# A change to a kernel

A Trainium2 kernel in Tile. Each change is traced through the code before it is run; then its result is given, and at the end why.

## The inputs

From the reference program:

~~~python
D_MODEL = 1024
BATCH = 1
SEQ = 1024
DEPTH = 1
DEC_BATCH = 8
DEC_SEQ = 4
PAST_LEN = 8192
PAGE_SIZE = 128
A_WIDTH = D_MODEL // 2
A_GROUPS = 4
A_GROUP_DIM = A_WIDTH // A_GROUPS
CHUNK = 128
B_HEADS = 8
HEAD_DIM = 64
B_WIDTH = B_HEADS * HEAD_DIM
KV_HEADS = 2
GQA = B_HEADS // KV_HEADS
BLOCK = 64
N_SELECT = 16
WINDOW = 512
CMP_HIDDEN = HEAD_DIM
N_KV_SLOTS = 6
N_PAGED_SLOTS = 4
QBLOCK = 128
D_FF = ((8 * D_MODEL // 3) + 127) // 128 * 128
CONV_W = 3
EPS = 1e-6
NEG = -1e30
FORCE_SCORE = 1e4
PAD_POS = -(2 ** 30)
KV_COLS = N_KV_SLOTS * KV_HEADS * HEAD_DIM
IN_COLS = 2 * A_WIDTH + B_WIDTH + KV_COLS + 3 * B_HEADS + 2 * D_MODEL
SPLIT_IDX = (2 * A_WIDTH, 2 * A_WIDTH + B_WIDTH, 2 * A_WIDTH + B_WIDTH + KV_COLS,
             2 * A_WIDTH + B_WIDTH + KV_COLS + 3 * B_HEADS)
kernel_name = "hybrid_gmlp_nsa_convffn_adaln_step"
~~~

The reference program's inputs, by name, type and shape:

~~~text
x_prompt: float32 [1, 1024, 1024]
x_sample: float32 [8, 4, 1024]
cache_kv: float32 [1, 640, 128, 4, 2, 64]
state_kv_win: float32 [1, 8, 512, 2, 2, 64]
state_ffn_conv: float32 [1, 8, 2, 5632]
page_table: int32 [8, 64]
c_prompt: float32 [1, 1024]
c_sample: float32 [8, 1024]
w_ada: float32 [1, 1024, 6144]
b_ada: float32 [1, 6144]
g_norm1: float32 [1, 1024]
w_in: float32 [1, 1024, 4376]
ln_v_g: float32 [1, 512]
ln_v_b: float32 [1, 512]
w_spatial: float32 [1, 4, 128, 128]
b_spatial: float32 [1, 4, 128]
cmp_pe: float32 [1, 2, 64, 64]
cmp_w1: float32 [1, 2, 64, 64, 64]
cmp_b1: float32 [1, 2, 64]
cmp_w2: float32 [1, 2, 64, 64]
cmp_b2: float32 [1, 2, 64]
w_branch_a: float32 [1, 512, 1024]
w_branch_b: float32 [1, 512, 1024]
w_out: float32 [1, 1024, 1024]
g_norm2: float32 [1, 1024]
w_up: float32 [1, 1024, 5632]
w_conv: float32 [1, 3, 5632]
b_conv: float32 [1, 5632]
w_down: float32 [1, 2816, 1024]
g_final: float32 [1024]
~~~

## The kernel

This version passes the check below. Parts that the changes do not touch are left out, as marked.

~~~python
from contextlib import ExitStack
import concourse.bass as bass
import concourse.tile as tile
from concourse import mybir
F32 = mybir.dt.float32
F32R = mybir.dt.float32r
BF = mybir.dt.bfloat16
I32 = mybir.dt.int32
AF = mybir.ActivationFunctionType
OP = mybir.AluOpType
AX = mybir.AxisListType
PSUM = bass.MemoryType.PSUM
R = 1056
NP = 1024
CH = ((0, 384), (384, 768), (768, 1056))
HR, HB = 528, 264
HQ = 304
# ... lines 18 to 20 left out
US = 2265
S2, S3 = 4, 2
EARLY = 8
TILES = (4, 5, 1, 6, 0, 7, 2, 3)
# ... lines 25 to 29 left out
class TP:
# ... lines 31 to 33 left out
    def __call__(self, shape, dt=F32, tag=None, bufs=None):
        TP.count += 1
        kw = {"name": f"t{TP.count}"}
        if tag is not None:
            kw["tag"] = tag
            kw["bufs"] = bufs
        return self.pool.tile(shape, dt, **kw)
    def release(self):
        self.pool.release()
def step_kernel(tc, A):
# ... lines 44 to 53 left out
    def behind(ins):
        queue = ExitStack()
        for i in ins:
            queue.enter_context(tc.issue_after(i.ins))
        return queue
    def new_pool(name, side=None):
        kw = {} if side is None else {"side": side}
        return TP(tc.alloc_tile_pool(name=name, bufs=1, reuse_waits="tile", **kw))
    dram = TP(tc.alloc_tile_pool(name="dram", bufs=1, space=bass.MemoryType.DRAM))
    def psum_pool(n):
        return TP(tc.alloc_tile_pool(name=f"psum{n}", bufs=1, reuse_waits="tile", space=PSUM))
    psum = psum_pool(0)
    def pA():
        return psum([128, 512], F32, "A", 4)
# ... lines 68 to 75 left out
    C = new_pool("consts")
    C2 = new_pool("consts2", "right")
    S = new_pool("slots")
    NS = 24
    def slot(dt=F32):
        return S([128, R], dt, "S", NS)
    ident = C([128, 128])
    pool.memset(ident, 1.0)
    pool.affine_select(out=ident, in_=ident, pattern=[[-1, 128]], compare_op=OP.is_equal,
                       fill=0.0, base=0, channel_multiplier=1)
    identb = C2([128, 128], BF)
# ... lines 87 to 89 left out
    maskb = C2([128, 256], BF)
    pool.memset(maskb, 0.0)
    pool.affine_select(out=maskb[:, 0:128], in_=maskb[:, 0:128], pattern=[[1, 128]],
                       compare_op=OP.is_gt, fill=NEG, base=0, channel_multiplier=-1)
    pool.affine_select(out=maskb[:, 128:256], in_=maskb[:, 128:256], pattern=[[-1, 128]],
                       compare_op=OP.is_ge, fill=NEG, base=0, channel_multiplier=1)
    rep = C2([128, 128])
    pool.memset(rep, 0.0)
    for kk in range(-3, 4):
        pool.affine_select(out=rep, in_=rep, pattern=[[-1, 128]], compare_op=OP.not_equal,
                           fill=1.0, base=32 * kk, channel_multiplier=1)
    cg4 = C2([128, 4])
# ... lines 102 to 104 left out
    cmp01 = C2([128, 8, 16], BF)
    pool.memset(cmp01, 1.0)
    pool.affine_select(out=cmp01, in_=cmp01, pattern=[[128, 8], [-64, 16]], compare_op=OP.is_ge,
                       fill=0.0, base=1 - 64, channel_multiplier=1)
    cmpadd = C2([128, 8, 16], BF)
    dve.tensor_scalar(cmpadd, cmp01, -1.0, -NEG, op0=OP.add, op1=OP.mult)
    tmpi = new_pool("ints", "right")
    pi = tmpi([128, 1], I32)
    pool.iota(pi, pattern=[[0, 1]], base=0, channel_multiplier=1)
    ci = tmpi([128, 128], I32)
    pool.iota(ci, pattern=[[1, 128]], base=0, channel_multiplier=0)
# ... lines 116 to 130 left out
    grp = C2([128, 128])
# ... lines 132 to 134 left out
    new_win = C2([128, 2, 32], BF)
# ... lines 136 to 140 left out
    new_sel = C2([128, 8, 32], BF)
# ... lines 142 to 146 left out
    old_win = C2([128, 4])
# ... lines 148 to 153 left out
    bt_sel = C2([128, 2, 128])
# ... lines 155 to 158 left out
    head01 = C2([128, 8])
    c_raw = col(0, 127)
    dve.tensor_scalar(head01, c_raw[:, 0:8], p_head, None, op0=OP.is_equal)
    tri32 = C2([128, 32])
# ... lines 163 to 166 left out
    tmpi.release()
    W = new_pool("weights", "right")
    wq, RAWS = sync, 4
    R1 = new_pool("r1", "right")
    R0 = new_pool("r0")
    hblk = R1([32, 2, 64])
    pool.memset(hblk, 1.0)
    pool.affine_select(out=hblk, in_=hblk, pattern=[[-16, 2], [0, 64]], compare_op=OP.is_ge,
                       fill=0.0, base=0, channel_multiplier=1)
    pool.affine_select(out=hblk, in_=hblk, pattern=[[16, 2], [0, 64]], compare_op=OP.is_ge,
                       fill=0.0, base=15, channel_multiplier=-1)
    cT = R0([128, 8, 9])
    sync.dma_start(cT, A["cT"])
    X = R0([128, 8, R])
    xs = [X[:, k] for k in range(8)]
    def x_load(c):
        a, b = CH[c]
# ... lines 184 to 187 left out
    bada = C2([128, 48])
# ... lines 189 to 191 left out
    sc = C2([128, 8, 32])
# ... lines 193 to 198 left out
    WP = 524
    def ada_load(ch, raw, per, queue):
        tiles = []
        for p0 in range(0, 8, per):
            t = raw()
            queue.dma_start(t, A["w_ada"][ch][:, p0 * 512:(p0 + per) * 512])
            tiles.append(t)
        return tiles
    def ada_chunk(ch, tiles, per, own, bank, bank2):
        ps = bank()
        for h in range(2):
            for g in range(4):
                k = 4 * h + g
                mm(ps[32 * g:32 * g + 32], sc[:, k], tiles[k // per][:, (k % per) * 512:(k % per + 1) * 512],
                   h == 0, h == 1)
        modev = own()
        yield act.copy(modev, ps)
# ... lines 216 to 254 left out
    def newton_rsqrt(v, n):
# ... lines 256 to 261 left out
        roots.append(dve.scalar_tensor_tensor(y, t, 1.5, y, op0=OP.add, op1=OP.mult))
# ... lines 263 to 270 left out
    def split(t, hi, lo):
        act.copy(hi, t)
        dve.tensor_tensor(lo, t, hi.bitcast(F32), op=OP.subtract)
    RB = R0([128, R])
    def x_stats(c):
        a, b = CH[c]
# ... lines 277 to 284 left out
    def x_mult(c):
        a, b = CH[c]
        for k in range(8):
            (pool if k % 3 == 2 else dve).tensor_tensor(xs[k][:, a:b], xs[k][:, a:b], RB[:, a:b], op=OP.mult)
    def wload(src, n):
        raw = W([128, WP], F32, "raw", RAWS)[:, 0:n]
        wq.dma_start(raw, src)
        hi = W([128, WP], F32R, "hi", 4)[:, 0:n]
        lo = W([128, WP], F32R, "lo", 4)[:, 0:n]
        split(raw, hi, lo)
        return hi, lo
    def rows_weights(ch):
        return [wload(A["w_rows"][ch][:, p0 * 262:(p0 + 2) * 262], 524) for p0 in range(0, 8, 2)]
    half = lambda: slot()[:, 0:1024]
    early = {ch: ada_load(ch, half, 2, sync) for ch in (0, 2, 1, 3)}
    wr = rows_weights(2)
    x_stats(0)
    for n, ch in enumerate((0, 2, 1, 3)):
        if n < 2:
            x_stats(n + 1)
        for _ in ada_chunk(ch, early[ch], 2, lambda: slot()[:, 0:512], pU, pT):
            pass
        if n == 1:
            with behind(roots[-1:]):
                for c in range(3):
                    x_mult(c)
    ptab = C2([8, 64], I32)
    act.dma_start(ptab, A["pt"])
    dve.tensor_scalar(ptab, ptab, 0, 639, op0=OP.max, op1=OP.min)
    w1s = [slot() for _ in range(4)]
# ... lines 315 to 318 left out
    w2 = C2([128, 2, 64])
# ... lines 320 to 322 left out
    b1 = C2([128, 1])
    act.dma_start(b1, A["b1"])
    b2k = C2([128, 1])
    for h in range(2):
        act.dma_start(b2k[64 * h:64 * h + 64], A["b2"][0:64])
    b2v = C2([128, 2, 64])
# ... lines 329 to 332 left out
    hh = [slot(F32R) for _ in range(8)]
    hl = [slot(F32R) for _ in range(8)]
    def h_tile(k, a, b):
# ... lines 336 to 345 left out
        hi = act.copy(hh[k][:, a:b], t)
        return hi, (pool if k % 3 == 2 else dve).tensor_tensor(hl[k][:, a:b], t, hh[k][:, a:b].bitcast(F32),
                                                                 op=OP.subtract)
    def weights_t(src, K):
        hi, lo = [], []
        for p0 in range(0, K, 4):
            n = min(4, K - p0)
            a, b = wload(src[:, p0 * 128:(p0 + n) * 128], n * 128)
            for i in range(n):
                hi.append(a[:, i * 128:(i + 1) * 128])
                lo.append(b[:, i * 128:(i + 1) * 128])
        return hi, lo
    def products(w, xh, xl, a, b, evac, behind=(), bank=pA):
        ps = bank()[:, 0:b - a]
        K = len(xh)
        for k in reversed(range(K)):
            with ExitStack() as queue:
                for step, ins in behind:
                    if K - 1 - k >= step:
# ... lines 365 to 369 left out
    def dense(src, K, xh, xl, evac, load_weights=weights_t):
        w = load_weights(src, K)
        for a, b in CH:
# ... lines 373 to 376 left out
    G = C2([128, 9, 24])
    vs_new = C2([128, 256])
    dve.memset(vs_new, 0.0)
    def rows(ch, steps=[(tt, k) for tt in range(9) for k in range(8)]):
        hi, lo = [], []
        for a, b in wr:
            for i in range(2):
                hi.append(a[:, i * 262:(i + 1) * 262])
                lo.append(b[:, i * 262:(i + 1) * 262])
        banks = {}
        for tt, k in steps:
            n = 128 if tt < 8 else 32
            c0 = tt * 128
            x0 = min(c0, R - 128)
            if k == 0:
                banks[tt] = pA()[:, 0:262]
            ps = banks[tt]
            mm(ps, hh[k][:, x0:x0 + 128], hi[k], k == 0, False)
            mm(ps, hh[k][:, x0:x0 + 128], lo[k], False, False)
            mm(ps, hl[k][:, x0:x0 + 128], hi[k], False, k == 7)
# ... lines 397 to 410 left out
            pool.dma_start(A["o_rows"][ch - 2][c0:c0 + n], rk)
# ... lines 412 to 422 left out
    KC, VC = slot(), slot()
# ... lines 424 to 427 left out
    b1t = C2([128, 1])
    pages, starts, freed = ([], [], []), [], {}
    def load_pages(items, after=None, share=(1, 4, 6), depth=2):
        for n in range(0, len(items), 4):
            i = items[n][2]
# ... lines 433 to 437 left out
                return nc.values_load_multi_w_load_instructions(
                    ptab[i // 64:i // 64 + 1, i % 64:i % 64 + 4], engines=[kind],
                    min_val=0, max_val=639, skip_runtime_bounds_check_because="the table was clamped on chip")[1]
            with ExitStack() as order:
                if len(before) >= depth:
                    order.enter_context(tc.issue_after(before[-depth].ins))
                if own and after is not None:
                    order.enter_context(tc.issue_after(after.ins))
                rs = load()
            for (dst, src, _), r in zip(items[n:n + 4], rs):
                d = queue.dma_start(dst, src[bass.ds(r, 1)].rearrange("g p c -> p (g c)"))
            before.append(d)
            starts.append(d)
    hidden = []
    paged = {}
    def compress_load(n):
        b, half = n // 2, n % 2
# ... lines 455 to 461 stand in the diff
            compress_load(n)
        st, home = paged.pop(n)
        ps = pU()
        for d in range(32):
            for s in range(2):
                m = mm(ps[64 * s:64 * s + 64, 0:128], w1(d, s),
                       st[:, :, s * 128 + 4 * d:s * 128 + 4 * d + 4], d == 0, d == 31)
            if d == 0 and hidden:
                compress_end(m)
        return n, ps, home
    def compress_act(n, ps, home):
        g = small(128, "pa", 3).rearrange("p (h c) -> p h c", h=2) if n == 15 else PG([128, 2, 64], F32, "g", 1)
        freed[home] = act.activation(g.rearrange("p h n -> p n h"), ps[:, 0:128].rearrange("p (n h) -> p n h", h=2),
                                     AF.Gelu_apprx_tanh, bias=b1t)
        hidden.append((n, g))
    def compress_end(m=None, bank=None):
        n, g = hidden.pop()
        b, half = n // 2, n % 2
        q0 = 64 * half
        pt = (bank or (pT if n >= 14 else pU))()
        with behind([m] if m else []):
            for h in range(2):
                mm(pt[64 * h:64 * h + 64, 0:64], w2[:, 0], g[:, h], True, True)
            for h in range(2):
                mm(pt[q0:q0 + 64, 64 + 64 * h:128 + 64 * h], g[:, h], w2[:, 1], True, True)
        with tc.high_priority() if n >= 14 else ExitStack():
            dve.tensor_scalar(kc_of(b)[:, 64 * half:64 * half + 64], pt[:, 0:64], b2k, None, op0=OP.add)
# ... lines 489 to 494 left out
    for c in range(3):
        with behind(last):
            for k in range(8):
                last = h_tile(k, *CH[c])
        rows(2, [(tt, k) for h in (range(4), range(4, 8)) for tt in range(3 * c, 3 * c + 3) for k in h])
    R0.release()
    PG = new_pool("pages")
    with behind(last):
# ... lines 503 to 505 left out
    first = compress(0)
    kcb = C2([128, 2, 16])
    dve.memset(kcb, 0.0)
    vcb = C2([128, 4, 128])
    dve.memset(vcb, 0.0)
    ps = pU()
# ... lines 512 to 531 left out
    compress_act(*first)
    compress_load(1)
    R1.release()
    RV = new_pool("rv", "right")
    RV2 = new_pool("rv2", "right")
# ... lines 537 to 544 left out
    pool.affine_select(out=wsp, in_=wsp, pattern=[[0, 4], [1, 128]], compare_op=OP.is_ge,
                       fill=0.0, base=0, channel_multiplier=-1)
# ... lines 547 to 557 left out
    def step(n):
        compress_act(*compress(n))
        if n < 15:
            compress_load(n + 1)
    rows(0)
    wr = rows_weights(1)
    step(1)
    rows(1)
    step(2)
# ... lines 567 to 570 left out
        st = RV2([128, 6], F32, "bn", 2)[0:n]
        dve.bn_stats(st, vn[tt])
        dve.bn_aggr(mv[0:n, tt], st)
    vv = C2([128, 9])
# ... lines 575 to 587 left out
    sig_d = dram([16, 128, R])
    stored = []
    ya_d = dram([4, 128, R])
    for j in range(4):
        u = slot()
        dense(A["w_t"][j], 8, hh, hl,
# ... lines 594 to 603 left out
                                  bsp[:, j, None, :].to_broadcast([128, 4, 128]), op=OP.add)
            else:
                mm(ps[:, 0:32], vn[8][:, 128 * j:128 * j + 128], wsps[:, j].rearrange("p b t -> p (b t)"), True, True)
                dve.tensor_tensor(tmp[:, 0:32].rearrange("p (b t) -> p b t", t=4),
                                  ps[:, 0:32].rearrange("p (b t) -> p b t", t=4),
                                  bsp[:, j, None, 0:4].to_broadcast([128, 8, 4]), op=OP.add)
            uc = u[:, 512 * s:512 * s + w]
            pool.tensor_tensor(uc, uc, tmp[:, 0:w], op=OP.mult)
        pool.dma_start(ya_d[j], u)
        if j % 2 == 0:
# ... lines 614 to 621 stand in the diff
    dve.memset(QB, 0.0)
    k_new = C2([128, 2, 32])
    GR = C2([128, 2, 3])
    GS = C2([128, 8])
    MB = C2([128, 8, 32])
    YCW = C2([128, 2, 128])
    def small(w, tag, bufs):
        return C2([128, w], F32, tag, bufs)
    def blocks(gr, bank):
        pt = bank()
        mm(pt[:, 0:24], bt_sel[0:32, gr], G[0:32, 8], True, True)
        gt = small(24, "sm24", 1).rearrange("p (a h) -> p a h", h=8)
        dve.tensor_tensor(gt, pt[:, 0:24].rearrange("p (b h) -> p b h", h=8),
                          head01[:, None, :].to_broadcast([128, 3, 8]), op=OP.mult)
        dve.tensor_reduce(GR[:, gr], gt, axis=AX.X, op=OP.add)
        g4 = small(4, "pg", 1)
        dve.tensor_scalar(g4, cg4, GR[:, gr, 1:2], None, op0=OP.mult)
        ps = bank()
        for i in range(4):
            b = 4 * gr + i
            mm(ps[32 * i:32 * i + 32, 0:128], QB[:, b].rearrange("p h t g -> p (h t g)"), kc_of(b), True, True)
        nm = small(1, "ps", 3)
        dve.tensor_reduce(nm, ps[:, 0:128], axis=AX.X, op=OP.max, negate=True)
        p = small(128, "pa", 3)
        su = small(1, "ps", 3)
        act.activation(p, ps[:, 0:128], AF.Exp, bias=nm, accum_out=su)
        r = small(1, "ps", 3)
# ... lines 649 to 651 left out
        yield US * 6
# ... lines 653 to 657 left out
        MA = small(128, "pa", 3)
# ... lines 659 to 661 left out
        m8 = small(8, "m8", 2)
        dve.max(m8, wk)
        dve.match_replace(wk, m8, wk, -1.0)
        m8 = small(8, "m8", 2)
# ... lines 666 to 671 left out
        pct = small(128, "pa", 3)
        act.copy(pct, pt[:, 0:128])
        yield US * 8
# ... lines 675 to 681 left out
        for i in range(4):
            mm(po[32 * i:32 * i + 32, 0:128], pct[:, 32 * i:32 * i + 32], vc_of(4 * gr + i), True, True)
        oc = small(128, "pa", 3)
        dve.tensor_scalar(oc, po[:, 0:128], GR[:, gr, 0:1], None, op0=OP.mult)
        yield US * 2.5
        pt = bank()
        mm(pt[:, 0:128], oc, ident, True, True)
        dve.tensor_copy(YCW[:, gr], pt[:, 0:128])
    first_blocks = blocks(0, pU)
    quarter = lambda ts, k0, c: [tuple(t[:, c:c + HQ] for t in (hh[k], hl[k])) for k in range(k0, k0 + 4)]
# ... lines 692 to 710 stand in the diff
        dve.tensor_tensor(f1, f0, h11, op=OP.add)
        dve.tensor_tensor(f1, f1, l11, op=OP.add)
        parts_into(f1, *T2[k])
        pool.tensor_tensor(e, h21, f1, op=OP.subtract)
        pool.tensor_tensor(e, e, l21, op=OP.add)
# ... lines 716 to 722 stand in the diff
            pool.tensor_tensor(d, l12, l11, op=OP.subtract)
            dve.tensor_tensor(g, h12, h11, op=OP.subtract)
# ... lines 725 to 731 stand in the diff
        for k in range(4):
            hi, lo = x[k]
            mm(ps, w[0][k], hi, first and k == 0, False, not (first and last))
# ... lines 735 to 749 stand in the diff
        add = lambda o, x, y: dve.tensor_tensor(o, x, y, op=OP.add)
        s1, s2 = sum_tile(0), sum_tile(1)
        pool.tensor_tensor(s1, a21, a22, op=OP.add)
        pool.tensor_tensor(s2, s1, a11, op=OP.subtract)
        w = weight_parts(a11)
        quarter_products(w, rest[0:4], plain[0], True, False)
        quarter_products(w, B11, X, True, True)
        act.copy(g[:, first], X)
        w = weight_parts(a12)
        quarter_products(w, rest[4:8], plain[0], False, True)
        quarter_products(w, B21, X, False, True)
# ... lines 761 to 773 stand in the diff
        s3, s4 = a21, a12
        pool.tensor_tensor(s3, a11, a21, op=OP.subtract)
        pool.tensor_tensor(s4, a12, s2, op=OP.subtract)
        yield
        if closing:
            w = weight_parts(a22)
            quarter_products(w, rest[4:8], plain[1], False, True)
            ev(g[:, third], plain[1])
            Y = pA()[:, 0:HQ]
            quarter_products(w, T4, Y, True, True)
            quarter_products(weight_parts(s1), B12, Z, True, True)
            ev(g[:, second], Z)
            quarter_products(weight_parts(s4), B22, Z, False, True)
            ev(t[:, second], Z)
            w = weight_parts(s2), weight_parts(s3)
            quarter_products(w[0], T2, S, True, True)
            for o in (t, g):
                add(o[:, second], g[:, first], o[:, second])
            add(t[:, second], S, t[:, second])
            quarter_products(w[1], T3, S, False, True)
            add(g[:, first], Y, g[:, first])
            add(g[:, second], S, g[:, second])
# ... lines 796 to 804 stand in the diff
        add(g[:, second], Z, g[:, second])
        w = weight_parts(a22)
# ... lines 807 to 815 stand in the diff
        yield t, g
    def gate(o, x):
        act.activation(o, x, AF.Tanh, scale=0.5)
    def scaled(o, x):
        act.mul(o, x, 0.125)
    def copied(o, x):
        if o is not x:
            act.copy(o, x)
    def query(j, q):
        for h in range(2):
            dve.tensor_copy(QB[64 * h:64 * h + 64, :, h, :, j],
                            q[64 * h:64 * h + 64, NP:R].rearrange("p (b t) -> p b t", t=4))
        pool.dma_start(q_d[j], q)
    def merge_gate(j, sg):
        dve.tensor_scalar(sg, sg, 0.5, 0.5, op0=OP.mult, op1=OP.add)
        stored.append(pool.dma_start(sig_d[j], sg))
    kr_of = []
    def key(j, kr):
        kr_of.append(kr)
        dve.tensor_copy(k_new[:, j], kr[:, NP:R])
        pool.dma_start(A["o_k"][j], kr)
# ... lines 837 to 865 stand in the diff
    KH, KL = [], []
    def key_tiles(j):
        k0, k1 = slot(F32R), slot(F32R)
        l0, l1 = slot(F32R), KX([128, NP], F32R) if j else slot(F32R)
        f = kr_of[j][:, 0:NP]
        for h, k, l in ((0, k0, l0), (1, k1, l1)):
            own, other = slice(64 * h, 64 * h + 64), slice(64 - 64 * h, 128 - 64 * h)
            act.copy(k[own, 0:NP], f[own])
            act.copy(k[other, 0:NP], f[own])
            dve.tensor_tensor(l[own, 0:NP], f[own], k[own, 0:NP].bitcast(F32), op=OP.subtract)
            dve.tensor_copy(l[other, 0:NP], l[own, 0:NP].bitcast(F32))
        KH.append((k0, k1))
        KL.append((l0, l1))
    def queries(i, l, qf=None):
        c0 = 128 * i
        qs = slot(F32R)
        if qf is None:
            dve.tensor_copy(qs[0:1, 0:1], l[0:1, 0:1].bitcast(F32))
        for j in range(4):
            q = qf[:, 128 * j:128 * j + 128] if qf is not None else qt[j][:, c0:c0 + 128]
            for h in range(2):
                own, other = slice(64 * h, 64 * h + 64), slice(64 - 64 * h, 128 - 64 * h)
                c = (4 * h + j) * 128
                act.copy(qs[own, c:c + 128], q[own])
# ... lines 890 to 897 stand in the diff
    PG.release()
    TR.release()
    W.release()
    KX = new_pool("kx", "right")
# ... lines 902 to 913 stand in the diff
    uses = []
    def page_buffer():
        n = len(uses)
        uses.append(None)
        assert n < 4 or uses[n - 4] is not None
        st = R3S([128, 4, 4, 256], F32, f"st{n % 4}", 1)
        return n, st, uses[n - 4] if n >= 4 else None
    YS = R3([128, 8, 32])
    near = {}
    def near_scores(gr):
        use, st, _ = page_buffer()
        st = st.rearrange("p a b c -> p (a b c)")
# ... lines 926 to 930 left out
        ps = pM()
# ... lines 932 to 960 left out
    def near_values(gr):
# ... lines 962 to 970 left out
        yield US * 2.5
# ... lines 972 to 981 left out
        use, st, after = page_buffer()
# ... lines 983 to 992 left out
        ps = pM()
# ... lines 994 to 1012 left out
    def sel_values(n, use, st, pst):
# ... lines 1014 to 1023 left out
        sel_state[b][2].append(o)
    def sel_merge(b):
# ... lines 1026 to 1030 left out
        yield US * 3
# ... lines 1032 to 1041 left out
        yield US * 4.5
# ... lines 1043 to 1051 left out
        yield US * 5
# ... lines 1053 to 1056 left out
    def ada_late():
        ch = next(ada_next)
        use, st, _ = page_buffer()
        st = st.rearrange("p a b c -> p (a b c)")
# ... lines 1061 to 1063 left out
        uses[use] = next(part)
        return part
    def v_of(kt, branch, h):
        c0 = (kt % 4) * 256 + branch * 128 + 64 * h
        return VV[kt // 4][:, c0:c0 + 64]
    tile_of = {}
    def qtile(i):
        tile_of[i] = [q_first if i == TILES[0] else queries(i, KL[1][0]), None]
        yield US * 0
        c0 = 128 * i
        ps = pM()
        for j in range(4):
            q = qf[:, 128 * j:128 * j + 128] if i == TILES[0] else qt[j][:, c0:c0 + 128]
# ... lines 1077 to 1092 left out
        yield US * 7
# ... lines 1094 to 1098 left out
    units = [(i, j) for i in TILES for j in range(4)]
    state = {}
    def span_of(i, branch):
        first = max(0, i - 4) if branch else 0
        return first, i + 1 - first
    def scores(n, branch, heads):
# ... lines 1105 to 1107 left out
        first, nk = span_of(i, branch)
        ps = pD()
        L = 128 * nk
        w = L if len(heads) == 2 else L // 2
        for c in range(2):
            h = heads[c % len(heads)]
            hd = 4 * h + j
            k0 = 128 * first + (0 if len(heads) == 2 else c * w)
# ... lines 1116 to 1124 left out
        P = slot()
# ... lines 1126 to 1143 left out
    def turn(n):
# ... lines 1145 to 1159 left out
        groups, rest = [], []
        for branch in range(2):
            nk = span_of(i, branch)[1]
            for k in range(0, nk, 4):
                w = min(4, nk - k)
                for h in range(2):
                    if w < 3:
                        rest.append((branch, h, k, w))
                    else:
                        groups.append([(branch, h, k, w)])
        while rest:
            take = []
            while rest and sum(p[3] for p in take) + rest[0][3] <= 4:
                take.append(rest.pop(0))
            groups.append(take)
# ... lines 1175 to 1183 left out
    def values(n):
# ... lines 1185 to 1192 left out
        for branch in range(2):
            first, nk = span_of(i, branch)
            for k in range(nk):
                for h in range(2):
                    mm(po[64 * h:64 * h + 64, 128 + 128 * branch:256 + 128 * branch], v_of(first + k, branch, h),
# ... lines 1198 to 1201 left out
        pool.tensor_tensor(qt[j][:, 128 * i:128 * i + 128], o[:, 0:128], o[:, 128:256], op=OP.add)
    pending = []
    def later(steps, wait):
        pending.append([spent[0] + wait, steps])
    def advance(p):
        wait = next(p[1], None)
# ... lines 1208 to 1215 left out
    def deal():
        nonlocal m
        one_more()
        if begin is not None and m < 33 and spent[0] >= max(begin + m * every, turned_at[0] + US * 1.2 if m else 0):
# ... lines 1220 to 1223 left out
    held, turned, turned_at = {}, {}, [0]
    def sel_step(m):
        if m:
# ... lines 1227 to 1230 left out
            if m % 4 == 0:
                later(sel_merge(m // 4 - 1), US * 2.5)
        if m < 32:
            held[m] = sel_scores(m)
            turned_at[0] = float("inf")
            def turning():
                turned[m] = sel_turn(m, held[m][2])
                turned_at[0] = spent[0]
                yield from ()
            later(turning(), US * 3)
    UNIT, SEL = 1504, 6400
    every = UNIT * sum(i + 2 + min(i + 1, 5) for i, _ in units[2:]) // 32 + SEL
    begin, m = None, 0
    ya, ah, al = [], [], []
    def ya_load():
        for i in (0, 2):
            use, st, _ = page_buffer()
            st = st.rearrange("p a b c -> p (a b c)")[:, 0:2 * R].rearrange("p (j r) -> p j r", r=R)
# ... lines 1249 to 1251 left out
        use, st, _ = page_buffer()
        st = st.rearrange("p a b c -> p (a b c)").rearrange("p (m c) -> p m c", c=512)
        sync.dma_start(st, A["w_ba"].rearrange("m p c -> p m c"))
        return st
    def ya_split(j):
        a, l = slot(F32R), slot(F32R)
        split(ya[j], a, l)
        ah.append(a)
        al.append(l)
    def near_turning(gr):
        near_turn(gr)
        yield from ()
    def step(n):
        nonlocal begin, wba
        ds, gs = attend(n), turn(n - 1)
        if n % 4 == 2 and n + 2 < len(units):
            later(qtile(units[n + 2][0]), 0)
        if ds:
            deal()
            ds.pop(0)()
        deal()
        if n >= 2:
            while tile_of[units[n - 2][0]][1] is None:
                hurry()
            values(n - 2)
        if gs:
            norm(n - 1)
        if n == 2:
            begin = spent[0]
        if n in (2, 6):
            near_scores(n // 4)
            later(near_turning(n // 4), US * 4.5)
        if n in (3, 7):
            later(near_values(n // 4), 0)
            one_more()
        rounds = max((len(gs) + 1) // 2, len(ds), 1)
        if n % 4 == 1 and n < 32:
            later(ada_late(), US * 2.5)
        if n >= len(units):
            for j in range(4)[2 * (n - len(units)):2 * (n - len(units)) + 2]:
                ya_split(j)
        for r in range(rounds):
            for _ in range(2):
                deal()
                if gs:
                    gs.pop(0)()
            deal()
            if ds:
                ds.pop(0)()
        if n == 0:
            while hidden:
                hurry()
            later(blocks(1, pM), 0)
        if n == len(units) - 1:
            wba = ya_load()
    wba = None
    with tc.manual_schedule(engines={mybir.EngineType.PE}):
        later(qtile(TILES[0]), 0)
        one_more()
# ... lines 1311 to 1317 stand in the diff
            m += 1
            sel_step(m - 1)
        ma = []
        def branch_a(m, bank):
            w = slot(F32R)
            split(wba[:, m], w[:, 0:512], w[:, 512:1024])
            w = [[w[:, c + 128 * k:c + 128 * k + 128] for k in range(4)] for c in (0, 512)]
            t = slot()
            dve.tensor_copy(t[0:1, 0:1], al[3].bitcast(F32)[0:1, R - 1:R])
            sync.dma_start(t, sig_d[m])
            for a, b in CH:
# ... lines 1329 to 1332 left out
            ma.append(t)
# ... lines 1334 to 1337 left out
    psum.release()
    psum = psum_pool(2)
    for gr in range(2):
        for j in range(4):
            for h in range(2):
                own = slice(64 * h, 64 * h + 64)
                dve.tensor_tensor(
                    qt[j][own, NP + 16 * gr:NP + 16 * gr + 16].rearrange("p (b t) -> p b t", t=4),
# ... lines 1346 to 1348 left out
    for m in range(3, 8):
        branch_a(m, pA)
    R3S.release()
    R3.release()
    KX.release()
    C2.release()
    W = new_pool("weights3", "right")
    def raw_load(src, late=lambda t: t):
        t = late(W([128, 512], F32, "raw", 6))[:, 0:src.shape[1]]
        sync.dma_start(t, src)
        return t
    def weights(src, K, late=lambda t: t):
        w = [], []
        for k in range(0, K, 4):
            hi, lo = parts(raw_load(src[:, 128 * k:128 * min(k + 4, K)], late))
            w[0].extend(hi)
            w[1].extend(lo)
        return w
    def parts(x):
        n = x.shape[1]
        hi, lo = (W([128, 512], F32R, tag, 4)[:, 0:n] for tag in ("hi", "lo"))
        split(x, hi, lo)
        return [[t[:, c:c + 128] for c in range(0, n, 128)] for t in (hi, lo)]
    N2 = new_pool("n2")
    R4 = new_pool("r4")
    for j in range(4):
        a, l = slot(F32R), slot(F32R)
        split(qt[j], a, l)
        yh.append(a)
        yl.append(l)
    mh = [R4([128, R], F32R) for _ in range(8)]
    ml = [R4([128, R], F32R) for _ in range(8)]
    late = []
    for m in range(8):
        t = slot()
        dve.tensor_copy(t[0:1, 0:1], yl[3].bitcast(F32)[0:1, R - 1:R])
        sync.dma_start(t, sig_d[8 + m])
        def evac(a, b, ps, t=t, m=m):
            ins = dve.tensor_tensor(t[:, a:b], t[:, a:b], ps, op=OP.mult)
            pool.tensor_tensor(t[:, a:b], ma[m][:, a:b], t[:, a:b], op=OP.add)
            late.append(lambda: split(t[:, a:b], mh[m][:, a:b], ml[m][:, a:b]))
# ... lines 1390 to 1395 left out
    def residual(x, f, gate, a, b, ps, base):
        e = min(b, NP)
        dve.scalar_tensor_tensor(x[:, a:e], ps[:, 0:e - a], gate[:, f, 0:1], base[:, a:e], op0=OP.mult, op1=OP.add)
        if b > NP:
            t = C([128, 8, 4], F32, "rt", 2)
            dve.tensor_tensor(t, ps[:, NP - a:R - a].rearrange("p (b t) -> p b t", t=4),
                              gate[:, f, 1:9, None].to_broadcast([128, 8, 4]), op=OP.mult)
            dve.tensor_tensor(x[:, NP:R].rearrange("p (b t) -> p b t", t=4),
                              base[:, NP:R].rearrange("p (b t) -> p b t", t=4), t, op=OP.add)
# ... lines 1405 to 1415 left out
    x1 = [slot() for _ in range(8)]
    x1_d = dram([8, 128, R])
# ... lines 1418 to 1420 left out
    hr = [slot() for _ in range(8)]
    BS = [slot(F32R) for _ in range(8)]
# ... lines 1423 to 1430 left out
    for a, b in CH:
# ... lines 1432 to 1444 left out
    R4.release()
    N2.release()
    R5 = new_pool("r5")
    T2, T3, T1 = ([R5([128, R], F32R) for _ in range(4)] for _ in range(3))
    R5B = new_pool("r5b")
# ... lines 1450 to 1453 left out
    ff_d = dram([22, 128, R])
    copied = []
    def half_products(w, x, banks, behind=(), start=True):
        steps = list(behind)
        for c in range(2):
            with ExitStack() as queue:
                for step, ins in behind:
                    if c >= step:
                        queue.enter_context(tc.issue_after(ins.ins))
                for k in range(4):
                    hi, lo = (x[k][:, HR * i + HB * c:HR * i + HB * c + HB] for i in range(2))
                    ps = banks[c][:, 0:HB]
                    mm(ps, w[0][k], hi, start and k == 0, False, not start)
                    mm(ps, w[0][k], lo, False, False, not start)
                    mm(ps, w[1][k], hi, False, k == 3, not start)
# ... lines 1469 to 1474 left out
    def pieces(up, half):
        if half == 0:
# ... lines 1477 to 1481 left out
    def conv(n, up):
        us = up[:, 1026:RU].rearrange("p (b t) -> p b t", t=6)
        copied.append(pool.tensor_copy(cout[:, n, 0:2], up[:, 1024:1026]))
# ... lines 1485 to 1491 left out
    def first_products(j, behind=()):
        t = slot()
        X = [pA(), pA()]
        for i in range(2):
            half_products([w[4 * i:4 * i + 4] for w in early[j]], BS[4 * i:4 * i + 4], X,
                          behind[1:] if i else behind[0:1], not i)
# ... lines 1498 to 1500 left out
    def pair_weights(j):
        a11, a12, a21, a22 = (raw_load(A["w_up"][n][:, c:c + 512]) for n in (j, 22 + j) for c in (0, 512))
# ... lines 1503 to 1505 left out
        t0, t1 = (R5B([128, RU], F32, "acc", 2) if j == 0 else slot() for _ in range(2))
        s1, s2, s3, s4 = t0[:, 0:512], t0[:, 512:1024], t1[:, 0:512], t1[:, 512:1024]
        def add_up():
            eng = pool if j else dve
            eng.tensor_tensor(s1, a21, a22, op=OP.add)
            eng.tensor_tensor(s2, s1, a11, op=OP.subtract)
            eng.tensor_tensor(s3, a11, a21, op=OP.subtract)
            eng.tensor_tensor(s4, a12, s2, op=OP.subtract)
        if j:
            add_up()
        return cst, (a11, a12, a22), (s1, s2, s3, s4), add_up
    def pair(j, cst, raws, sums, add_up, begun=None):
        (a11, a12, a22), (s1, s2, s3, s4) = raws, sums
# ... lines 1519 to 1524 left out
        def add(up, half, banks, other):
            for o, c, c0, n in pieces(up, half):
                dve.tensor_tensor(o, by4(banks[c][:, c0:c0 + n], n), other(c, c0, n), op=OP.add)
# ... lines 1528 to 1531 left out
        S, Z = [pT(), pT()], [pU(), pU()]
        if begun is None:
            X = [pA(), pA()]
# ... lines 1535 to 1538 left out
            product(s2, T2, S)
            add(ua, 1, S, p1)
# ... lines 1541 to 1543 left out
            product(s3, T3, S, False)
            add(ug, 1, S, p1)
            product(s1, T1, Z)
            add(ug, 1, Z, half_of(ug))
            product(a22, T4, S, False)
            add(ug, 0, S, p1)
# ... lines 1550 to 1552 left out
        else:
            p1, u3 = part_of(begun, 0), part_of(begun, HR)
            act.copy(ua[:, 2:2 + HR], begun[:, HR:R])
            product(s2, T2, S)
            add(ua, 1, S, p1)
            if j:
                product(s1, T1, Z)
                product(s3, T3, S, False)
                other = p1
            else:
                S, Z = Z, S
                product(s3, T3, S)
                other = half_of(ua)
            for c, c0, n in [(c, c0, n) for _, c, c0, n in pieces(ua, 1)]:
                dve.tensor_tensor(u3(c, c0, n), by4(S[c][:, c0:c0 + n], n), other(c, c0, n), op=OP.add)
            if j == 0:
                Z = [pT(), pT()]
                product(s1, T1, Z)
            add(ug, 1, Z, u3)
            X = [pA(), pA()]
            product(a22, T4, X)
# ... lines 1574 to 1582 left out
        pool.tensor_tensor(a[:, NP:R].rearrange("p (b t) -> p b t", t=4), sa, sg, op=OP.mult)
        pool.dma_start(ff_d[j], a[:, 0:R])
# ... lines 1585 to 1590 left out
    b2 = lambda k: hr[k][:, HR:R]
    T4, B22, F = [], [], []
    def turned(x, t):
        act.copy(t[:, 0:HR], x)
        dve.tensor_tensor(t[:, HR:R], x, t[:, 0:HR].bitcast(F32), op=OP.subtract)
        return t
    def sums_of(k):
        h2_tile(k, *done)
        h2_tile(4 + k, *done)
        f = slot()
        F.append((f[:, 0:HR], f[:, HR:R]))
        dve.tensor_tensor(F[k][0], b2(4 + k), b2(k), op=OP.subtract)
        dve.tensor_tensor(F[k][1], F[k][0], b1(k), op=OP.add)
        turned(F[k][1], T2[k])
    loaded = [pair_weights(0)]
    begun = [first_products(0, [(1, m1), (0, m1), (1, m2)])]
    sums_of(0)
    with behind(last_root):
        loaded[0][3]()
    begun.append(first_products(1, [(0, m2), (0, m2), (0, m2)]))
    sums_of(1)
    early.append(weights(A["w_up"][2], 8))
    sums_of(2)
    begun.append(first_products(2))
    early.append(weights(A["w_up"][3], 8))
    sums_of(3)
    begun.append(first_products(3))
# ... lines 1618 to 1622 left out
    for k in range(4):
        dve.tensor_tensor(b1(4 + k), b1(4 + k), F[k][1], op=OP.subtract)
        T4.append(turned(b1(4 + k), slot(F32R)))
    for k in range(4):
        B22.append(turned(b2(4 + k), slot(F32R)))
    for n, j in enumerate(PAIRS):
        end = pair(j, *(pair_weights(j) if j else loaded[0]), begun[j] if j < len(begun) else None)
# ... lines 1630 to 1638 left out
    def ff_pair(c):
        (a, b), k0 = CH[c], len(ff[c])
        w = b - a
        for k in (k0, k0 + 1):
            home = (0 if k < 6 else 1, 2 if k < 6 else 0 if k < 16 else 1, 0 if k < 6 else 1 if k < 16 else 2)[c]
            t = R6([128, 768], F32R, "ff", 16) if home == 1 else R6B([128, 768], F32R, "ff", 6) if home else slot(F32R)
            hi, lo = t[:, 0:w], t[:, 384:384 + w]
            sync.dma_start(lo.bitcast(F32), ff_d[k][:, a:b])
            split(lo.bitcast(F32), hi, lo)
            ff[c].append((hi, lo))
    def down_weights(m, k0, n):
        wd[m].extend(zip(*weights(A["w_down"][m][:, 128 * k0:128 * (k0 + n)], n, late)))
    def down(m, f, ps, k0, k1, behind=()):
        for k in range(k0, k1):
            with ExitStack() as queue:
                for step, ins in behind:
                    if k >= step:
# ... lines 1656 to 1659 left out
    def y_tile(m, rb, a, b, row=None):
        if m in YP[a == CH[2][0]]:
# ... lines 1662 to 1664 left out
        (act if m % 2 and a == CH[2][0] else sync).dma_start(A["o_y"][m][:, a:b], x1[m][:, a:b])
# ... lines 1666 to 1670 left out
    R5B.release()
    R5.release()
    N2 = new_pool("n2", "right")
    R6 = new_pool("r6")
    R6B = new_pool("r6b")
    x1 = [slot() for _ in range(8)]
    done = None
    for n, (a, b) in enumerate(CH):
# ... lines 1679 to 1683 left out
        banks = {}
        for m in range(8):
            banks[m] = pA()[:, 0:b - a]
            if n == 0 and m < 2:
                continue
            if n == 0 and m == 2:
                for k in range(0, 22, 4):
# ... lines 1691 to 1693 left out
                    for i in range(3):
                        down(i, ff[n], banks[i], k, min(k + 4, 22))
# ... lines 1696 to 1701 left out
            else:
# ... lines 1703 to 1705 left out
                down(m, ff[n], banks[m], 0, 22, () if not done else ((12, m1),) if m == 0 else ((2, m2),))
            for i in range(3) if n == 0 and m == 2 else (m,):
                residual(x1[i], i, gate2, a, b, banks.pop(i), x1[i])
# ... lines 1709 to 1731 left out
    R6B.release()
    R6.release()
    N2.release()
    S.release()
    W.release()
    C.release()
    psum.release()
    dram.release()
def layouts(np, i):
    f = {}
    c = np.ascontiguousarray
    f["xT"] = np.concatenate([i["x_prompt"][0], i["x_sample"].reshape(32, 1024)], 0).T.reshape(8, 128, R)
# ... lines 1744 to 1751 left out
    def stat(a):
        K, M = a.shape
# ... lines 1754 to 1757 left out
    for n in range(4):
        a = np.concatenate([data[n], g[:, 6 * n:6 * n + 6]], 1)
        rows.append(a.reshape(8, 128, 262).transpose(1, 0, 2).reshape(128, 8 * 262))
# ... lines 1761 to 1784 left out
    return {k: c(a) for k, a in f.items()}
_OUTS = {
    "o_y": (8, 128, R), "o_rows": (2, R, 256), "o_k": (2, 128, R), "o_wsk": (8, 128, 512), "o_wsv": (8, 512, 128),
    "o_vch": (32, 512), "o_conv": (128, 44, 18),
}
def kernel(**inputs):
# ... lines 1791 to 1793 left out
    arrays = layouts(np, {k: np.asarray(v) for k, v in inputs.items()})
    nc = bacc.Bacc("TRN2", target_bir_lowering=False, num_devices=1)
    args = {}
    for k, a in arrays.items():
        args[k] = nc.dram_tensor(k, a.shape, mybir.dt.from_np(a.dtype), kind="ExternalInput").ap()
    for k, s in _OUTS.items():
# ... lines 1800 to 1803 left out
    y = r["o_y"].reshape(1024, R).T
    rows, kt = r["o_rows"], r["o_k"]
    ksel, kwin = kt[0].T, kt[1].T
    kv = np.stack([rows[0][:, 0:128], rows[0][:, 128:256], ksel, rows[1][:, 0:128]], 1).reshape(R, 4, 2, 64)
    win = np.stack([kwin, rows[1][:, 128:256]], 1).reshape(R, 2, 2, 64)
# ... lines 1809 to 1815 left out
~~~

## The check

Each version is built for the chip and then run in the instruction-level simulator with its race detector on. The run must end, and the outputs must be finite and agree with the reference within bounds. A version can fail by a data race, a semaphore race, a deadlock, NaN or inf, wrong values, a read of memory that it has not written, or a refusal by the build. The simulator fills memory that was never written with NaN and refuses most reads of bytes that still belong to an earlier tile. Tile gives a tile its slot at its first write; tiles of one tag take their slots in the order in which the code first writes them, while other ready work may be reordered; a deadlock over slots is found when the kernel is built.

## Change 1, to the kernel above

~~~diff
--- before.py
+++ after.py
@@ -455,7 +455,7 @@
         home = "a"
         st = PG([128, 32, 256], F32, "st", 1)
         load_pages([(st[:, i], A["pcmp"], b * 64 + half * 32 + i) for i in range(32)], freed.get(home),
-                   (1, 4, 6) if n < 4 else ())
+                   (1, 4, 6) if n < 4 else (1,))
         paged[n] = st, home
     def compress(n):
         if n not in paged:
@@ -614,8 +614,6 @@
             step(3 + j // 2)
     RV2.release()
     RV.release()
-    W.release()
-    W = new_pool("weights2", "right")
     TR = new_pool("tr", "right")
     q_d = dram([4, 128, R])
     QB = C2([128, 8, 2, 4, 4])
@@ -692,19 +690,16 @@
     B11, B12, B21, B22 = quarter(hh, 0, 0), quarter(hh, 0, HQ), quarter(hh, 4, 0), quarter(hh, 4, HQ)
     T2, T3, T4 = ([(TR([128, HQ], F32R), TR([128, HQ], F32R)) for _ in range(4)] for _ in range(3))
     f32 = lambda x: (x[0].bitcast(F32), x[1].bitcast(F32))
-    homes = [0]
-    def out_tile():
-        homes[0] += 1
-        return TR([128, R], F32, "o", 1) if homes[0] % 3 == 0 else slot()
-    def sum_tile(i):
-        return TR([128, 512], F32, f"sum{i}", 1)
+    sums = slot()
+    sum_tile = lambda i: sums[:, 512 * i:512 * i + 512]
     def parts_into(x, hi, lo):
         act.copy(hi, x)
         dve.tensor_tensor(lo, x, hi.bitcast(F32), op=OP.subtract)
-    def sums_of(k, e):
+    def sums_of(k):
         (h11, l11), (h12, l12), (h21, l21), (h22, l22) = (f32(x[k]) for x in (B11, B12, B21, B22))
-        t = TR([128, R], F32, "o", 1)
+        t = slot()
         f0, f1, d = (t[:, HQ * i:HQ * i + HQ] for i in range(3))
+        e = sum_tile(k % 2)[:, 0:HQ]
         pool.tensor_tensor(d, l22, l12, op=OP.subtract)
         dve.tensor_tensor(f0, h22, h12, op=OP.subtract)
         dve.tensor_tensor(f0, f0, d, op=OP.add)
@@ -716,7 +711,7 @@
         parts_into(f0, *T3[k])
         parts_into(e, *T4[k])
     def last_sums():
-        t = TR([128, R], F32, "o", 1)
+        t = slot()
         for k in range(4):
             (h11, l11), (h12, l12) = (f32(x[k]) for x in (B11, B12))
             g, d = (t[:, c:c + HQ] for c in ((0, HQ), (HQ, 2 * HQ))[k % 2][0:1] + (2 * HQ,))
@@ -725,7 +720,7 @@
             dve.tensor_tensor(g, g, d, op=OP.add)
             parts_into(g, *B12[k])
     def weight_parts(x):
-        hi, lo = (W([128, 512], F32R, tag, 3) for tag in ("hi", "lo"))
+        hi, lo = (W([128, WP], F32R, tag, 4)[:, 0:512] for tag in ("hi", "lo"))
         split(x, hi, lo)
         return [[t[:, c:c + 128] for c in range(0, 512, 128)] for t in (hi, lo)]
     def quarter_products(w, x, ps, first, last):
@@ -735,15 +730,29 @@
             mm(ps, w[0][k], lo, False, False, not (first and last))
             mm(ps, w[1][k], hi, False, last and k == 3, not (first and last))
     rest = [tuple(t[:, 2 * HQ:R] for t in (hh[k], hl[k])) for k in range(8)]
-    def pair_load(m, n):
+    def raw_weights(items):
         raws = []
-        for j, c in ((m, 0), (n, 0), (n, 512), (m, 512)):
-            raws.append(W([128, 512], F32, "raw", 4))
+        for j, c in items:
+            raws.append(W([128, WP], F32, "raw", RAWS)[:, 0:512])
             pool.dma_start(raws[-1], A["w_t"][j][:, c:c + 512])
         return raws
-    def pair(raws, ev, opening=False, closing=False):
+    def pair_load(m, n):
+        return raw_weights(((m, 0), (n, 0), (n, 512), (m, 512)))
+    def plain_output(raws, ev, between):
+        out = slot()
+        banks = [pA()[:, 0:b - a] for a, b in CH]
+        for half in range(2):
+            w = weight_parts(raws[half])
+            for (a, b), ps in zip(CH, banks):
+                x = [(hh[k][:, a:b], hl[k][:, a:b]) for k in range(4 * half, 4 * half + 4)]
+                quarter_products(w, x, ps, half == 0, half == 1)
+                if half:
+                    ev(out[:, a:b], ps)
+            between(half)
+        return out
+    def pair(raws, ev, closing=False):
         a11, a21, a22, a12 = raws
-        g, t = out_tile(), out_tile()
+        g, t = slot(), slot()
         first, second, third = slice(0, HQ), slice(HQ, 2 * HQ), slice(2 * HQ, R)
         plain = [pA()[:, 0:R - 2 * HQ] for _ in range(2)]
         X, S, Z = pA()[:, 0:HQ], pT()[:, 0:HQ], pT()[:, 0:HQ]
@@ -761,13 +770,9 @@
         ev(t[:, third], plain[0])
         ev(t[:, first], X)
         yield t, g
-        if opening or closing:
+        if closing:
             quarter_products(weight_parts(a21), rest[0:4], plain[1], True, False)
-        if opening:
-            quarter_products(weight_parts(a22), rest[4:8], plain[1], False, True)
-            ev(g[:, third], plain[1])
-            yield
-        if not (opening or closing):
+        else:
             quarter_products(weight_parts(s2), T2, S, True, True)
             add(t[:, second], S, g[:, first])
             quarter_products(weight_parts(a21), rest[0:4], plain[1], True, False)
@@ -796,9 +801,6 @@
             add(g[:, first], S, g[:, first])
             yield t, g
             return
-        if opening:
-            quarter_products(weight_parts(s2), T2, S, True, True)
-            add(t[:, second], S, g[:, first])
         quarter_products(weight_parts(s3), T3, S, False, True)
         add(g[:, second], S, g[:, first])
         quarter_products(weight_parts(s1), B12, Z, True, True)
@@ -807,9 +809,8 @@
         quarter_products(w, T4, S, False, True)
         add(g[:, first], S, g[:, first])
         ev(g[:, 0:2 * HQ], g[:, 0:2 * HQ])
-        if not opening:
-            quarter_products(w, rest[4:8], plain[1], False, True)
-            ev(g[:, third], plain[1])
+        quarter_products(w, rest[4:8], plain[1], False, True)
+        ev(g[:, third], plain[1])
         quarter_products(weight_parts(s4), B22, Z, False, True)
         add(t[:, second], Z, t[:, second])
         ev(t[:, second], t[:, second])
@@ -837,29 +838,29 @@
         if j == 1:
             for b in range(8):
                 pool.dma_start(A["o_wsk"][b][:, 508:512], kr[:, NP + 4 * b:NP + 4 * b + 4])
-    n = 5
-    PAIR = [(4, 5), (6, 7)] + [(10 + 2 * i, 11 + 2 * i) for i in range(8)] + [(9, 8)]
+    plain_raws = raw_weights(((4, 0), (4, 512), (5, 0), (5, 512)))
+    query(0, plain_output(plain_raws[0:2], scaled, lambda half: sums_of(half)))
+    step(5)
+    query(1, plain_output(plain_raws[2:4], scaled, lambda half: sums_of(2 + half)))
+    last_sums()
+    PAIR = [(6, 7)] + [(10 + 2 * i, 11 + 2 * i) for i in range(8)] + [(9, 8)]
     raws = pair_load(*PAIR[0])
-    for i in range(11):
-        fn, ev, base = ((query, scaled, 4) if i < 2 else (merge_gate, gate, 10) if i < 10 else
+    for i in range(10):
+        fn, ev, base = ((query, scaled, 4) if i < 1 else (merge_gate, gate, 10) if i < 9 else
                         (key, lambda o, x: act.copy(o, x), 8))
-        work = pair(raws, ev, i == 0, i == 10)
-        tiles = next(work)
+        work = pair(raws, ev, i == 9)
+        next(work)
+        if 0 < i < 9:
+            step(6 + i)
+        next(work)
         if i == 0:
-            for k in range(4):
-                sums_of(k, tiles[k % 2][:, HQ:2 * HQ])
-            next(work)
-            last_sums()
-        if i < 10:
-            step(n)
-            n += 1
-        next(work)
-        if i < 10:
+            step(6)
+        if i < 9:
             raws = pair_load(*PAIR[i + 1])
         out = next(work)
         for x, j in sorted(zip(out, PAIR[i]), key=lambda p: p[1]):
             fn(j - base, x)
-        if i in (5, 6, 7, 8):
+        if i in (4, 5, 6, 7):
             next(first_blocks, None)
     for b in range(8):
         pool.dma_start(A["o_wsv"][b][508:512], vs_new[4 * b:4 * b + 4, 128:256])
@@ -890,8 +891,10 @@
                 dve.tensor_tensor(qs[other, c:c + 128], q[own], qs[own, c:c + 128].bitcast(F32), op=OP.subtract)
         return qs
     qf = slot()[:, 0:512]
-    sync.dma_start(qf.rearrange("p (j c) -> p j c", j=4),
-                   q_d[:, :, 128 * TILES[0]:128 * TILES[0] + 128].rearrange("j p c -> p j c"))
+    fourteen = freed["a"]
+    with behind([fourteen]):
+        sync.dma_start(qf.rearrange("p (j c) -> p j c", j=4),
+                       q_d[:, :, 128 * TILES[0]:128 * TILES[0] + 128].rearrange("j p c -> p j c"))
     q_first = queries(TILES[0], None, qf)
     key_tiles(0)
     compress_act(*compress(15))
@@ -902,12 +905,13 @@
     R3 = new_pool("r3", "right")
     key_tiles(1)
     qt = [slot() for _ in range(4)]
-    for j in range(4):
-        sync.dma_start(qt[j], q_d[j])
     VV = [slot(), slot()]
-    for i in range(2):
-        sync.dma_start(VV[i][:, 0:1024].rearrange("p (k c) -> p k c", c=256),
-                       A["o_rows"][1][512 * i:512 * i + 512].rearrange("(k p) c -> p k c", p=128))
+    with behind([fourteen]):
+        for j in range(4):
+            sync.dma_start(qt[j], q_d[j])
+        for i in range(2):
+            sync.dma_start(VV[i][:, 0:1024].rearrange("p (k c) -> p k c", c=256),
+                           A["o_rows"][1][512 * i:512 * i + 512].rearrange("(k p) c -> p k c", p=128))
     psum.release()
     psum = psum_pool(1)
     R3S = new_pool("r3s")
@@ -1311,7 +1315,7 @@
         def ending():
             compress_end(None, pM)
             yield from ()
-        later(ending(), US)
+        later(ending(), US * 6)
         for n in range(len(units) + AHEAD):
             step(n)
         while m < 33:
~~~

### Trace

**1. The hunks, in order.**
- `compress_load`: for n >= 4 the `share` argument goes from `()` to `(1,)`. Touches page loads into `PG` tag "st".
- `W.release()` and `W = new_pool("weights2", "right")` go. The pool "weights" stays open under `TR`.
- `out_tile` and the `TR` tags "o", "sum0" and "sum1" go. `sums = slot()` is one tile of tag "S", and `sum_tile(i)` is a 512-column slice of it.
- `sums_of(k)` and `last_sums` take scratch from `slot()`, and `e` lives in `sum_tile(k % 2)`.
- `weight_parts` takes `[128, WP]` with 4 buffers of "hi" and "lo", sliced to 512.
- `raw_weights` and `plain_output` are new. `plain_output` uses three `pA` banks and one `slot()`.
- `pair` takes `g, t = slot(), slot()` and loses `opening`.
- The driver makes two plain outputs, then ten pairs, with the `step` calls moved.
- The loads of `qf`, `qt` and `VV` come under `behind([fourteen])`.
- `later(ending(), US * 6)` replaces `US`.

**2. Pool order.** Right side: `C2`, `W`, then `R1` (released), then `RV` and `RV2` (released), then `TR`. The later lines `TR.release()` and `W.release()` release the top first. Tile widths stay one per tag: "raw" is `[128, WP]` F32 in `wload` and in `raw_weights`, while "hi" and "lo" are `[128, WP]` F32R in `wload` and in `weight_parts`. Closed by the matching shapes.

**3. Space.** `TR` loses one `[128, R]` F32 tile (4224 bytes per partition) and two `[128, 512]` (4096 bytes), 8320 in all. `W` was 4 raw + 3 hi + 3 lo at 2048 = 20480 bytes and is now 12 at 2112 (2096 padded to a multiple of 32) = 25344, a growth of 4864. The net is a fall of 3456 bytes, so space closes.

**4. Steps of the compression.** Steps 3 and 4 come in the `j % 2 == 0` branch. The new driver calls `step(5)` between the plain outputs, `step(6)` in pair 0, and `step(6 + i)` for i = 1..8, giving 7..14. `compress(15)` follows with its pages loaded by `compress_load(15)` in step 14. Every n from 5 to 15 occurs once. `freed["a"]` at `fourteen = freed["a"]` is the activation of n = 14, a real instruction. Closed.

**5. Outputs covered.** Plain outputs give j = 4 and 5, `query` 0 and 1. Pair 0 is (6, 7) with base 4, giving `query` 2 and 3. Pairs 1..8 are (10, 11)..(24, 25) with base 10, giving `merge_gate` 0..15. Pair 9 is (9, 8) with base 8, `closing`. `first_blocks` advances at i = 4..7, after all four `query` calls have written `QB`. Indices close.

**6. Who writes T2, T3, T4 and B12 before pair 0?** `between(half)` runs `sums_of(0)` and `sums_of(1)` in the first plain output, then `sums_of(2)` and `sums_of(3)` in the second. `last_sums()` rewrites `B12` after the last plain product read it, and dependency tracking orders that write. `e` occupies columns 0:304 of each half of `sums`. `sum_tile(k % 2)` gives columns starting at 0 and at 512, so the two are disjoint, and `sums` is 1056 wide. Closed by these slices.

**7. Banks in the plain outputs.** `banks = [pA()[:, 0:b - a] for a, b in CH]` takes three of the four "A" banks. Half 0 starts each with k == 0, and half 1 finishes each. Each group has its own bank, so no start clears another group's bits. `step(5)` uses `pU` in `compress`. The next output needs three "A" banks, released after each `ev`. Closed.

**8. Tag "S": how many tiles are live during the pairs?** `NS = 24`, and every `slot()` is one of these 24. Live throughout:
- `hh`: 8, read as `B11`, `B12`, `B21`, `B22` and `rest` up to the last pair.
- `hl`: 8, likewise. That is 16.
- `w1s = [slot() for _ in range(4)]`: 4. `compress` multiplies by `w1(d, s)` for 32 × 2 values, each 64 columns wide since the output is 64 partitions: 4096 columns, four slots of 1024. `compress(15)` comes after the pairs. That is 20. The body of `w1` is left out, but the count fits the four tiles exactly.
- `KC, VC = slot(), slot()`: 2, written through `kc_of` and `vc_of` from the first `compress_end` and read by `blocks` in both groups. That is 22.

Two slots remain. Does the old code agree? `out_tile` put every third output in `TR`, rotating three homes of which two are slots, and `sum_tile` was in `TR`. A pair's `g` and `t` thus needed at most two slots: 22 + 2 = 24.

**9. Plain outputs on two spare slots.** `sums_of(0)` first writes `t` and `sums`, making 24. `t` is released after its last read, then `out` of output 4 takes that slot at its first `ev`. In `sums_of(1)`, scratch `t` finds 22 + `sums` + `out` = 24 taken. `out` has only its `query` copies and the DMA to `q_d` left, which do not read that `t`. They are ready work that may run ahead, so `out` can be freed. The second output goes likewise. This phase is slow but can move.

**10. Pair 0.** `sums` is one tile object written in `sums_of`, rewritten in every pair by `pool.tensor_tensor(s1, a21, a22, op=OP.add)`, and last read in the closing pair. It never releases in between: 23 taken. `act.copy(g[:, first], X)` is the first write of `g`: 24 taken. The first write of `t` is then `ev(t[:, third], plain[0])` or `ev(t[:, first], X)`, which needs a 25th.

What could free one?
- `g` is still read by `add(t[:, second], S, g[:, first])`, which writes `t` as well, so `g` waits for `t`.
- `sums` waits for later pairs, whose tiles are written after this `t`.
- `w1s` waits for `compress(15)`. Its page buffer and compress steps could perhaps run ahead, but `compress_act(*compress(15))` reads pages only, so can `w1s` be freed early by reordering?

**11. The last question followed.** `key_tiles(0)` stands before `compress(15)` but need not block it. Its `PG` buffer is the single "st" tile, loaded in order. The two "U" banks, and for n below 15 the `PG` "g" tile of one buffer, chain each step to the one before. Running all of n = 6..15 ahead of pair 0's `t` would need the compression matmuls to pass pair 0's on the PE. `compress(15)` also takes its matmuls after those of pairs 0 to 9 in program order. The old kernel has no need of such an overtaking, and a scheduler that must reach across nine pairs past blocked work is improbable. `hh` and `hl` are read by every later pair, and `KC` and `VC` by `blocks(1, pM)` much later. So the wait closes on itself: `t` needs a slot, and `g` needs `t`.

**12. Remaining places.** `weight_parts` holds at most two pairs at once in the closing pair, with 4 buffers: closed. `behind([fourteen])` wraps only `sync` DMAs while `fourteen` is an `act` instruction, so `issue_after` adds no order between them: closed. How `share` is read inside `load_pages` is left out, so `(1,)` stays open, but it seems only to pick queues and, where `own` is set, to add an `issue_after` behind the freed activation.

**13. Weighing.** Indices, widths, banks and space close. Tag "S" has 24 buffers against 16 + 4 + 2 + `sums` + `g` + `t` = 25 needed together in pair 0. The forecast is a deadlock over slots, found when the kernel is built. The residual doubt is the left-out body of `w1` and of `kc_of` and `vc_of`, and how far the scheduler may reach.

Verdict before the run: it deadlocks (chance of passing: 21 in 100).

### Result

The version deadlocked.

~~~text
DeadlockException: Deadlock detected!
Tile t3131_23522 (needed by I-23523, InstMemset from kernel.py::242) is waiting for a slot of tag 'rs' of pool 'consts' (bufs=3); all of that tag's slots are held by t2043_15789, t2112_16174, t2189_16583.
Tile t453_3947 (needed by I-4012, InstActivation from kernel.py::821) is waiting for a slot of tag 'S' of pool 'slots' (bufs=24); all of that tag's slots are held by t143_546, t144_547, t145_548, t146_549, t154_573, t155_574, t156_575, t157_576, t158_577, t159_578, t160_579, t161_580, t162_581, t163_582, t164_583, t165_584, t166_585, t167_586, t168_587, t169_588, t172_592, t173_593, t418_3493, t452_3946.
Tile t502_4607 (needed by I-4608, InstDMACopy from kernel.py::737) is waiting for a slot of tag 'raw' of pool 'weights' (bufs=4); all of that tag's slots are held by t471_4228, t472_4230, t473_4232, t474_4234.
Tile t498_4572 (needed by I-4574, InstTensorCopy from kernel.py::272) is waiting for a slot of tag 'hi' of pool 'weights' (bufs=4); all of that tag's slots are held by t475_4236, t479_4270, t481_4301, t492_4363.
Tile t629_5996 (needed by I-6006, InstDMACopy from kernel.py::448) is waiting for a slot of tag 'st' of pool 'pages' (bufs=1); all of that tag's slots are held by t590_5598.
If the tiles on a line above must be live at the same time, raise bufs= for their tag or give some of them another tag.
  line 1805, in kernel: with tile.TileContext(nc, schedule_with_timeline_sim=True) as tc:
~~~

## Trying a fix

Step 10 found it. Of the 24 "S" holders, t143 to t146 are likely `w1s`, the sixteen from t154 `hh` and `hl`, t172 and t173 `KC` and `VC`, t418 `sums`, t452 `g`; t453 is pair 0's `t`, the 25th. `sums = slot()` set it off.

~~~diff
--- before.py
+++ after.py
@@ -691,6 +691,5 @@
     T2, T3, T4 = ([(TR([128, HQ], F32R), TR([128, HQ], F32R)) for _ in range(4)] for _ in range(3))
     f32 = lambda x: (x[0].bitcast(F32), x[1].bitcast(F32))
-    sums = slot()
-    sum_tile = lambda i: sums[:, 512 * i:512 * i + 512]
+    sums = TR([128, 512])
     def parts_into(x, hi, lo):
         act.copy(hi, x)
@@ -700,5 +699,5 @@
         t = slot()
         f0, f1, d = (t[:, HQ * i:HQ * i + HQ] for i in range(3))
-        e = sum_tile(k % 2)[:, 0:HQ]
+        e = sums[:, 0:HQ]
         pool.tensor_tensor(d, l22, l12, op=OP.subtract)
         dve.tensor_tensor(f0, h22, h12, op=OP.subtract)
@@ -758,7 +757,7 @@
         X, S, Z = pA()[:, 0:HQ], pT()[:, 0:HQ], pT()[:, 0:HQ]
         add = lambda o, x, y: dve.tensor_tensor(o, x, y, op=OP.add)
-        s1, s2 = sum_tile(0), sum_tile(1)
-        pool.tensor_tensor(s1, a21, a22, op=OP.add)
-        pool.tensor_tensor(s2, s1, a11, op=OP.subtract)
+        s2 = sums
+        pool.tensor_tensor(s2, a21, a22, op=OP.add)
+        pool.tensor_tensor(s2, s2, a11, op=OP.subtract)
         w = weight_parts(a11)
         quarter_products(w, rest[0:4], plain[0], True, False)
@@ -777,6 +776,7 @@
             add(t[:, second], S, g[:, first])
             quarter_products(weight_parts(a21), rest[0:4], plain[1], True, False)
-        s3, s4 = a21, a12
+        s3, s1, s4 = a11, a21, a12
         pool.tensor_tensor(s3, a11, a21, op=OP.subtract)
+        pool.tensor_tensor(s1, a21, a22, op=OP.add)
         pool.tensor_tensor(s4, a12, s2, op=OP.subtract)
         yield
~~~

Tag "S" now holds 22 long-lived tiles plus `g` and `t`, exactly 24. `sums` costs 2048 bytes in `TR`, so the net fall of 3456 shrinks to 1408 and space should close. `s3` and `s1` overwrite `a11` and `a21` after their last other readers, with the same arithmetic. All four raw tiles now stay until late in the pair, but nothing in that pair needs the next load. A fault hidden behind the first deadlock remains possible. Chance of passing: 80 in 100.

The patched version passed the check.

The pass confirms that tag "S" fits once `sums` leaves it, and that the space closes; the patched version was not run on a chip. The patch cures the fault for the check. It gives up the sums' home in a slot and the two alternating homes of `e`, and it holds the tile of `a11` longer, since `s3` now lives there until `weight_parts(s3)` has read it. No run tested the in-place `s1` and `s3` alone.

## Why change 1 failed

The rule comes from the check's text: tiles of one tag are first written in code order, and each needs a free slot, so the tiles that must be live together may not outnumber the buffers. Before the change, `sum_tile` and every third output of `out_tile` had their homes in `TR`. That left the two spare slots for the outputs of a pair.

On a chip. The build stops while the instructions are being ordered, so no program exists and nothing reaches a chip.

The trace in hindsight. The forecast was right. Step 10 decided it, on step 8's count.

Step 10 is false in one phrase: `compress_act(*compress(15))` "reads pages only". `compress` also multiplies by `w1(d, s)`, whose tiles step 8 itself counted, so they stay held until then.

Step 11 rested on a guess, that overtaking nine pairs was "improbable"; the result shows that no such overtaking rescued the build. The left-out body of `w1` was a stated doubt, and the holders listed fit the count. Step 9's tight plain-output phase did get through, since the first pair's `g` already held its slot.

The patched version bears the count out: with `sums` in `TR` it builds and passes, with `g` and `t` of every pair still in tag "S".

To carry over. When a change moves scratch from a pool of its own into a shared slot tag, count all tiles of that tag that must be live together at the tightest point. A tile allocated once outside a loop counts as one slot from its first write to its last access; a later trip that rewrites it does not free the slot in between.
